# A change to a kernel

A Trainium2 kernel in Tile. Each change is traced through the code before it is run; then its result is given, and at the end why.

## The inputs

From the reference program:

~~~python
D_MODEL = 1024
BATCH = 1
SEQ = 256
DEPTH = 2
CTX_LEN = 256
GRID_W = 64
HEAD_DIM = 64
ROPE_THETA = 10000.0
EPS = 1e-6
Q_BLOCK = 128
N_BRANCH = 4
BRANCH_WIDTH = 256
A_HEADS = 4
A_KV_HEADS = 2
B_HEADS = 4
B_Q_RANK = 256
B_KV_RANK = 128
B_NOPE = 64
B_ROPE = 32
B_V = 64
C_HEADS = 4
C_KV_HEADS = 2
WINDOW = 128
WIN_BLOCK = 128
POOL_WINDOWS = (2, 4, 8, 16)
POOL_GROUPS = 4
POOL_DIM = 64
D_FF = ((8 * D_MODEL + 3 * 256 - 1) // (3 * 256)) * 256
IN_SPLITS = (A_HEADS * HEAD_DIM, A_KV_HEADS * HEAD_DIM, A_KV_HEADS * HEAD_DIM,
             B_Q_RANK, B_KV_RANK, B_ROPE,
             C_HEADS * HEAD_DIM, C_KV_HEADS * HEAD_DIM, C_KV_HEADS * HEAD_DIM,
             POOL_GROUPS * POOL_DIM, N_BRANCH * D_MODEL)
D_IN = sum(IN_SPLITS)
kernel_name = 'hybrid_prefix_diffusion_block'
_drawn_inputs = setup_inputs
def setup_inputs(seed: int = 0) -> dict:
    key = jax.random.key(seed)
    ks = iter(jax.random.split(key, 32))
    f32 = jnp.float32
    L = DEPTH
    def nrm(shape, fan_in):
        return jax.random.normal(next(ks), shape, f32) * fan_in ** -0.5
    def gain(shape, noise=0.02):
        return 1.0 + noise * jax.random.normal(next(ks), shape, f32)
    return {
        'x': jax.random.normal(next(ks), (BATCH, SEQ, D_MODEL), f32),
        'c': jax.random.normal(next(ks), (BATCH, D_MODEL), f32),
        'ctx': jax.random.normal(next(ks), (BATCH, CTX_LEN, D_MODEL), f32),
        'c_ctx': jax.random.normal(next(ks), (D_MODEL,), f32),
        'ada_w': nrm((L, D_MODEL, 6 * D_MODEL), D_MODEL),
        'ada_b': 0.02 * jax.random.normal(next(ks), (L, 6 * D_MODEL), f32),
        'mix_pre_g': gain((L, D_MODEL)),
        'mix_post_g': gain((L, D_MODEL)),
        'ffn_pre_g': gain((L, D_MODEL)),
        'ffn_post_g': gain((L, D_MODEL)),
        'w_in': nrm((L, D_MODEL, D_IN), D_MODEL),
        'a_qn_g': gain((L, HEAD_DIM)),
        'a_kn_g': gain((L, HEAD_DIM)),
        'b_qa_g': gain((L, B_Q_RANK)),
        'b_kva_g': gain((L, B_KV_RANK)),
        'b_w_qb': nrm((L, B_Q_RANK, B_HEADS * (B_NOPE + B_ROPE)), B_Q_RANK),
        'b_w_kvb': nrm((L, B_KV_RANK, B_HEADS * (B_NOPE + B_V)), B_KV_RANK),
        'c_sink': jax.random.normal(next(ks), (L, C_HEADS), f32),
        'd_w_pool': nrm((L, POOL_GROUPS, POOL_DIM, POOL_DIM), POOL_DIM),
        'd_scale': gain((L, POOL_GROUPS * POOL_DIM), 0.1),
        'w_branch': nrm((L, N_BRANCH, BRANCH_WIDTH, D_MODEL), BRANCH_WIDTH),
        'w_out': nrm((L, D_MODEL, D_MODEL), D_MODEL),
        'w_ffn1': nrm((L, D_MODEL, D_FF), D_MODEL),
        'w_ffn3': nrm((L, D_MODEL, D_FF), D_MODEL),
        'w_ffn2': nrm((L, D_FF, D_MODEL), D_FF),
    }
def setup_inputs(seed=0):
    import zlib
    import numpy as np
    out = dict(_drawn_inputs(seed))
    spreads = {}
    factors = {'mix_pre_g': 3.89,
     'mix_post_g': 3.946,
     'ffn_pre_g': 3.545,
     'ffn_post_g': 4.506,
     'a_qn_g': 8.0,
     'a_kn_g': 8.0,
     'b_qa_g': 8.0,
     'b_kva_g': 8.0,
     'c_sink': 8.0}
    for name, (base, spread) in spreads.items():
        noise = np.random.default_rng([zlib.crc32(name.encode()), seed]).standard_normal(out[name].shape)
        drawn = base * np.exp(spread * noise) if base else spread * noise
        out[name] = jnp.asarray(drawn.astype(out[name].dtype))
    for name, factor in factors.items():
        out[name] = (out[name] * factor).astype(out[name].dtype)
    return out
~~~

## The kernel

This version passes the check below. Parts that the changes do not touch are left out, as marked.

~~~python
from contextlib import ExitStack
import numpy as np
import concourse.bass as bass
import concourse.tile as tile
from concourse import mybir
F = mybir.dt.float32
R = mybir.dt.float32r
BF = mybir.dt.bfloat16
AF = mybir.ActivationFunctionType
ALU = mybir.AluOpType
AX = mybir.AxisListType
D = 1024
NK = 8
LAYERS = 2
D_FF = 2816
NF = D_FF // 128
C_QA, C_KA, C_QBA, C_KVBA, C_QC, C_KC, C_U, C_G = 0, 256, 512, 768, 928, 1184, 1440, 1696
EPS = 1e-6
WB = 8
RB = 4
TB = 2
HB = 3
ZT = 2
PN = 0
OF = 2
FB = 28
GB = 4
PB = 2
FZ = (0, 2, 0, 0, 1)
FILL = (2.0, 1.8)
RATE = (0.3, 0.45, 0.9, 1.0)
CUT = (3, 6)
XPOS = (1, 0)
PUMP = ((0, 20, 2.5, 2.5, 7.5, 15), (15, 0, 30, 20, 2.5, 0))
NEG = -1e30
def shape_tables():
    t = np.arange(256)
    row, col = (t // 64).astype(np.float32), (t % 64).astype(np.float32)
    def rope(rot):
        n = rot // 4
        inv = np.float32(10000.0) ** (-np.arange(n, dtype=np.float32) / np.float32(n))
        ang = np.concatenate([row[:, None] * inv, col[:, None] * inv], axis=-1).astype(np.float32)
        c, s = np.cos(ang).astype(np.float32), np.sin(ang).astype(np.float32)
        return np.concatenate([c, c, -s, s], axis=-1)
    def tok(a):
        return np.ascontiguousarray(a.reshape(2, 128, -1).transpose(1, 0, 2))
    r64, r32 = tok(rope(64)), tok(rope(32))
    pool = np.zeros((4, 256, 256), np.float32)
    for g, w in enumerate((2, 4, 8, 16)):
        for i in range(256):
            a, b = max(i - w // 2, 0), min(i + w - w // 2, 256)
# ... lines 52 to 55 left out
    mask = np.zeros((128, 2, 128), np.float32)
    mask[:, 0][i[None, :] > i[:, None]] = NEG
    mask[:, 1][i[None, :] < i[:, None]] = NEG
    return {"rope64": r64, "rope32": r32, "pool": pool, "mask": mask, "ident": np.eye(128, dtype=np.float32)}
class Backbone:
    def __init__(self, tc, ctx, d):
        self.tc, self.nc, self.d = tc, tc.nc, d
        p = lambda name, bufs=1, **k: ctx.enter_context(tc.tile_pool(name=name, bufs=bufs, **k))
# ... lines 64 to 69 left out
        self.psg = p("psg", 4, space=bass.MemoryType.PSUM)
        self.psa = p("psa", 4, space=bass.MemoryType.PSUM)
        self.H = [tuple(self.hp.tile([128, 512], R, tag=f"h{k}{x}", name="h") for x in "hl") for k in range(NK)]
        self.head = {}
    def act(self, out, in_, func=AF.Copy, **k):
        return self.nc.scalar.activation(out, in_, func, **k)
    def tt(self, out, a, b, op):
        return self.nc.vector.tensor_tensor(out=out, in0=a, in1=b, op=op)
    def ts(self, out, a, s1, s2=None, op0=ALU.mult, op1=ALU.add):
        if s2 is None:
            return self.nc.vector.tensor_scalar(out=out, in0=a, scalar1=s1, scalar2=None, op0=op0)
        return self.nc.vector.tensor_scalar(out=out, in0=a, scalar1=s1, scalar2=s2, op0=op0, op1=op1)
    def stt(self, out, a, s, b, op0, op1):
        return self.nc.vector.scalar_tensor_tensor(out=out, in0=a, scalar=s, in1=b, op0=op0, op1=op1)
    def split(self, h, l, src, scale=None):
        if scale is None:
            self.act(h, src)
            self.tt(l, src, h.bitcast(F), ALU.subtract)
        else:
            self.act(h, src, scale=scale)
            self.stt(l, src, scale, h.bitcast(F), ALU.mult, ALU.subtract)
    def sm(self, n, tag):
        return self.small.tile([128, n], F, tag=tag, name=tag)
    def pow_half(self, v, n, tag):
        r = self.sm(n, "r" + tag)
        self.nc.gpsimd.tensor_tensor(out=r, in0=v, in1=self.mhalf[:, 0:n], op=ALU.pow)
        return r
    def rstd(self, ss, n, n_el, tag):
        v = self.sm(n, "v" + tag)
        self.ts(v, ss, 1.0 / n_el, EPS)
        return self.pow_half(v, n, tag)
    def wpair(self):
        return tuple(self.wp.tile([128, 512], R, tag=x, name=x, bufs=WB) for x in ("wh", "wl"))
    def wload(self, src, nk, n, pair=None):
        raw = self.wp.tile([128, 1024], F, tag="raw", name="raw", bufs=RB)
        rv = raw[:, 0:nk * n].rearrange("p (k n) -> p k n", k=nk)
        self.nc.sync.dma_start(rv, src)
        out, step = [], 512 // n
        for k0 in range(0, nk, step):
            m = min(step, nk - k0)
            h, l = (pair or self.wpair)()
            self.split(h[:, 0:m * n], l[:, 0:m * n], rv[:, k0:k0 + m].rearrange("p k n -> p (k n)"))
            out += [(h[:, i * n:(i + 1) * n], l[:, i * n:(i + 1) * n]) for i in range(m)]
            self.tick()
        return out
    def tick(self):
        self.due += self.rate
        while self.due >= 1:
            self.due -= 1
            next(self.bg, None)
    def background(self, g, rate):
        self.bg, self.rate, self.due = g, rate, 0.0
    def wunit(self, w, c0, n, k0=0, nk=NK, pair=None):
        v = w.rearrange("(k p) n -> p k n", p=128)
        out = []
        step = 1024 // n
        for k in range(k0, k0 + nk, step):
            m = min(step, k0 + nk - k)
            out += self.wload(v[:, k:k + m, c0:c0 + n], m, n, pair)
        return out
    def gemm(self, jobs, nk):
        for k in range(nk):
            for ps, lhs, rhs, opens in jobs:
                (ah, al), (bh, bl) = lhs[k], rhs[k]
                mm, last = self.nc.tensor.matmul, k == nk - 1
                mm(ps, ah, bh, start=k == 0 and opens, stop=False, skip_group_check=True)
                mm(ps, ah, bl, start=False, stop=False, skip_group_check=True)
                mm(ps, al, bh, start=False, stop=last, skip_group_check=True)
    def gemm1(self, ps, lhs, rhs):
        self.gemm([(ps, lhs, rhs, True)], len(lhs))
    def tr(self, out, in_):
        k = in_.shape[0]
        self.nc.tensor.transpose(out, in_, self.ident[0:k, 0:k])
    def pg(self):
        return self.psg.tile([128, 512], F, tag="g", name="g")
    def pa(self):
        return self.psa.tile([128, 512], F, tag="a", name="a")
    def setup(self):
        nc, d, c = self.nc, self.d, self.const
        t = lambda shape, name, dt=F: c.tile(shape, dt, name=name, tag=name)
        self.ident = t([128, 128], "ident")
        cin = self.tp.tile([16, 128], F, tag="cin", name="cin")
# ... lines 152 to 155 left out
        ones = self.tp.tile([128, 128], F, tag="ones", name="ones")
# ... lines 157 to 160 left out
        nc.vector.memset(self.mhalf, -0.5)
        ps = self.pa()
        self.tr(ps[:, 0:16], cin)
        th, u = t([128, 16], "silu_t"), t([128, 16], "silu_u")
        self.cs = t([128, 2, 8], "cs")
        self.act(th, ps[:, 0:16], AF.Tanh, scale=0.5)
        self.stt(u, th, 1.0, ps[:, 0:16], ALU.add, ALU.mult)
        self.ts(self.cs.rearrange("p a b -> p (a b)"), u, 0.5)
        nc.vector.reduce_sum(self.quads, self.ident.rearrange("p (q c) -> p c q", q=4), axis=AX.X)
    def vectors(self, l):
        d, c, g = self.d, self.const, self.nc.sync.dma_start
        vin = self.tp.tile([85, 128], F, tag=f"vin{l}", name="vin")
        row = lambda a: a[l].rearrange("(k p) -> k p", p=128)
        at = 0
        for name in ("mix_pre_g", "ffn_pre_g", "ada_b", "d_scale", "b_qa_g", "b_kva_g", "mix_post_g", "ffn_post_g"):
            r = row(d[name])
            g(vin[at:at + r.shape[0]], r)
            at += r.shape[0]
        yield
        ps = self.pa()
        self.tr(ps[:, 0:85], vin)
        col = c.tile([128, 85], F, tag=f"cols{l}", name="cols")
        self.act(col, ps[:, 0:85])
# ... lines 184 to 186 left out
    def tables(self):
        nc, d, c, g = self.nc, self.d, self.const, self.nc.sync.dma_start
        t = lambda shape, name, dt=F: c.tile(shape, dt, name=name, tag=name)
        self.r64, self.r32 = t([128, 2, 128], "r64"), t([128, 2, 64], "r32")
        g(self.r64, d["rope64"])
        g(self.r32, d["rope32"])
        mf = self.tp.tile([128, 2, 128], F, tag="mf", name="mf")
        g(mf, d["mask"])
        self.mask, self.identb = t([128, 2, 128], "mask", BF), t([128, 128], "identb", BF)
        nc.vector.tensor_copy(self.mask, mf)
        nc.vector.tensor_copy(self.identb, self.ident)
    def layer_consts(self, l):
        nc, d, c = self.nc, self.d, self.const
        t = lambda shape, name, dt=F: c.tile(shape, dt, name=name, tag=name)
        g = nc.gpsimd.dma_start
        gk = t([128, 2, 64], "gk")
        g(gk[:, 0], d["a_qn_g"][l].partition_broadcast(128))
        g(gk[:, 1], d["a_kn_g"][l].partition_broadcast(128))
        self.gk = gk
        self.rg = t([128, 2, 2, 128], "rg")
        for tt in range(2):
            self.tt(self.rg[:, tt, :, 0:64], gk, self.r64[:, tt:tt + 1, 0:64].to_broadcast([128, 2, 64]), ALU.mult)
            for a, b in ((0, 32), (32, 0)):
                self.tt(self.rg[:, tt, :, 64 + a:96 + a], gk[:, :, b:b + 32],
                        self.r64[:, tt:tt + 1, 64 + a:96 + a].to_broadcast([128, 2, 32]), ALU.mult)
        self.sink, self.nsink = t([128, 4], "sink"), t([128, 4], "nsink")
        g(self.sink, d["c_sink"][l].partition_broadcast(128))
        self.ts(self.nsink, self.sink, -1.0)
        wpl = t([128, 2, 128], "wpl")
        nc.vector.memset(wpl, 0.0)
        for i in range(4):
            o = 64 * (i % 2)
            g(wpl[o:o + 64, i // 2, o:o + 64], d["d_w_pool"][l, i])
        self.wpl = wpl
    def ada_first(self, load, vec):
        w = self.d["ada_w"][0].rearrange("(k p) n -> p k n", p=128)
        raw = {}
        for h in range(2):
            for k in range(0, NK, 2):
                for j in range(2):
                    t = self.tp.tile([128, 2, 512], F, tag="ada", name="ada", bufs=16)
# ... lines 228 to 233 left out
        for j in range(2):
            for s in range(2):
                self.mod[0, j, s] = self.const.tile([128, NK], F, tag=f"ada0{j}{s}", name="adac")
        def add(j, h, x, y):
            c = slice(4 * h, 4 * h + 4)
            for s in range(2):
                o = self.mod[0, j, s][:, c]
                self.tt(o, x[:, :, s], o if y is None else y[:, c], ALU.add)
        v = self.vsums()
        for h in range(2):
            cut = (CUT[h], 0)
            ps = [self.pg() for j in range(2)]
            acc = [self.ap_.tile([128, 512], F, tag="acc", name="acc", bufs=2) for s in range(2)]
# ... lines 247 to 260 left out
            for j in range(2):
                row = self.tp.tile([128, 512], F, tag="row", name="row", bufs=4)
                self.act(row[0:2], ps[j][0:2])
                x = pv[:, 8 + 8 * j:16 + 8 * j].rearrange("p (k s) -> p k s", s=2)
                for k in range(4):
                    self.tr(x[:, k], row[0:2, k * 128:(k + 1) * 128])
                add(j, h, x, self.cols[0]["ada"][:, NK:2 * NK] if j else None)
            yield
    def vsums(self):
        return self.small.tile([128, 2, 32], F, tag="vsum", name="vsum", bufs=2)
    def ada_step(self, acc, raw, s, k, first):
        if k == 0:
            first(acc, raw, self.cs[:, s, 0:1])
        else:
            self.stt(acc, raw, self.cs[:, s, k:k + 1], acc, ALU.mult, ALU.add)
    def quad_sums(self, v, acc, tr):
        self.nc.vector.transpose(tr, acc)
        self.nc.vector.reduce_sum(v, tr.rearrange("p (a b) -> p a b", b=32), axis=AX.X)
    def fold_quads(self, ps, v):
        n = v.shape[1] * v.shape[2] // 4
        for i in range(4):
            self.nc.tensor.matmul(ps[32 * i:32 * i + 32, 0:n], self.quads,
                                  v.rearrange("p s (k i) -> p i s k", i=4)[:, i], start=True, stop=True)
    def ada_cols(self, l, j, streams):
        out = {s: self.const.tile([128, NK], F, tag=f"ada{l}{j}{s}", name="adac") for s in streams}
# ... lines 286 to 288 left out
        def load(h, k):
            raw = self.wp.tile([128, 1024], F, tag="raw", name="araw", bufs=RB)
            c = slice(j * D + h * 512, j * D + h * 512 + 512)
            self.nc.sync.dma_start(raw.rearrange("p (k n) -> p k n", k=2), w[:, k:k + 2, c])
            return raw
        pairs = [(h, k) for h in range(2) for k in range(0, NK, 2)][1:]
        ahead = load(0, 0)
        yield
        for h in range(2):
            acc = {s: self.ap_.tile([128, 512], F, tag="acc", name="acc", bufs=2) for s in streams}
            for k in range(NK):
                if k % 2 == 0:
                    raw = ahead
                x = raw[:, k % 2 * 512:k % 2 * 512 + 512]
                for s in streams:
                    self.ada_step(acc[s], x, s, k, lambda o, x, c: self.act(o, x, scale=c))
                if k % 2 and pairs:
                    ahead = load(*pairs.pop(0))
                if k < NK - 1:
                    yield
            for i, s in enumerate(streams):
                self.quad_sums(v[:, s, 16 * h:16 * h + 16], acc[s], raw[:, i * 512:i * 512 + 512])
            yield
        yield
        ps = self.pa()
        self.fold_quads(ps, v[:, streams[0]:streams[-1] + 1])
        for i, s in enumerate(streams):
            self.tt(out[s], ps[:, 8 * i:8 * i + 8], self.cols[l]["ada"][:, j * NK:j * NK + 8], ALU.add)
    def ab(self, l, which, s, cs=(slice(0, NK),)):
        o = {"mix": 0, "ffn": 3}[which]
        sc = self.mod[l, o + 1, s]
        for c in cs:
            self.stt(sc[:, c], sc[:, c], 1.0, self.cols[l][which][:, c], ALU.add, ALU.mult)
        return sc, self.mod[l, o, s]
    def gate_rows(self, l, which, streams, bank):
        out = {}
        j, post = {"mix": (2, "mixp"), "ffn": (5, "ffnp")}[which]
        for s in streams:
            g = out[s] = self.tp.tile([128, D], F, tag="G", name="G", bufs=2)
            col = self.mod[l, j, s]
            self.tt(col, col, self.cols[l][post], ALU.mult)
            parts = [self.small.tile([128, NK], dt, tag="gc" + n, name="gc" + n) for dt, n in ((R, "h"), (R, "l"))]
            self.split(parts[0], parts[1], col)
            for h in range(2):
                ps = bank()
                for i, p in enumerate(parts):
                    dg = self.wp.tile([128, 512], R, tag="wl" if i else "wh", name="dg", bufs=WB)
                    for k in range(4):
                        o, c = dg[:, k * 128:(k + 1) * 128], p[:, 4 * h + k:4 * h + k + 1].bitcast(F)
                        if i:
                            self.act(o, self.ident, scale=c)
                        else:
                            self.ts(o, self.ident, c)
                    self.nc.tensor.matmul(ps, self.onesr, dg, start=i == 0, stop=i == 1)
                self.act(g[:, h * 512:h * 512 + 512], ps)
        return out
    def normed(self, x, ss, out):
        v = self.sm(1, "vn")
        self.ts(v, ss[:, 0:1], ss[:, 1:2], EPS, ALU.add, ALU.add)
        r = self.pow_half(v, 1, "n")
        for h in range(2):
            c = slice(h * 512, h * 512 + 512)
            self.ts(out[:, c], x[:, c], r)
    def turn_in(self, t, x, pss, ks):
        for k in ks:
            if k not in pss:
                pss[k] = self.pa()
            for i in range(2):
                o = i * 256 + t * 128
                self.tr(pss[k][:, o:o + 128], x[:, (k + i) * 128:(k + i + 1) * 128])
    def modulated(self, s, pss, ab, h):
        a, b = ab
        c = slice(s * 256, s * 256 + 256)
        for k, ps in pss.items():
            for i in range(2):
                t = self.tp.tile([128, 256], F, tag="hm", name="hm", bufs=HB)
                src = ps[:, i * 256:(i + 1) * 256]
                sc, bi = a[:, k + i:k + i + 1], b[:, k + i:k + i + 1]
                if i:
                    self.ts(t, src, sc, bi)
                else:
                    self.act(t, src, AF.Identity, scale=sc, bias=bi)
                self.split(h[k + i][0][:, c], h[k + i][1][:, c], t)
    def squares(self, x, junk, tag="ssn"):
        ss = self.sm(2, tag)
        for h in range(2):
            c = slice(h * 512, h * 512 + 512)
            self.act(junk[:, c], x[:, c], AF.Square, scale=1 / 32, accum_out=ss[:, h:h + 1])
        return ss
    def postnorm(self, u, ssp, x, square=True):
        v = self.sm(1, "vp")
        self.ts(v, ssp[:, 0:1], ssp[:, 1:2], EPS, ALU.add, ALU.add)
        r = self.pow_half(v, 1, "p")
        ss = self.sm(2, "ssn")
        for h in range(2):
            c = slice(h * 512, h * 512 + 512)
            self.stt(x[:, c], u[:, c], r, x[:, c], ALU.mult, ALU.add)
            if square:
                self.act(u[:, c], x[:, c], AF.Square, scale=1 / 32, accum_out=ss[:, h:h + 1])
        return ss
    def cols_of(self, h, c):
        return [(a[:, c], b[:, c]) for a, b in h]
    def tok(self, s, t):
        return slice(s * 256 + t * 128, s * 256 + t * 128 + 128)
    def group(self):
        return self.qp.tile([128, 5, 512], R, tag="grp", name="grp", bufs=GB)
    def tok_gemm(self, h, w, n, order, nk):
        out = {}
        for grp in order:
            jobs = []
            for s in grp:
                ps = self.pg()
                for t in range(2):
                    out[s, t] = ps[:, 256 * t:256 * t + n]
                    jobs.append((out[s, t], self.cols_of(h, self.tok(s, t)), w, t == 0))
            self.gemm(jobs, nk)
        return out
    def wide_gemm(self, h, w, nk, tiles, bank):
        pss = {k: bank() for k in tiles}
        self.gemm([(ps, self.cols_of(h, self.tok(*k)), w, True) for k, ps in pss.items()], nk)
        return pss
    def last_gemm(self, h, w, nk, tiles, evac, chain, turn):
        for i, k in enumerate(tiles):
            ps = self.pg()
            self.gemm([(ps, self.cols_of(h, self.tok(*k)), w, True)], nk)
            evac(1, {k: ps})
            chain(k)
            if 0 < i < 3:
                turn(tiles[i - 1])
        return [lambda k=k: turn(k) for k in tiles[min(2, len(tiles) - 1):]]
    def z_unit(self, l, c0, n, hs, streams):
        w = self.wunit(self.d["w_in"][l], c0, n)
        return self.tok_gemm(hs, w, n, [streams], NK).items()
    def put_v(self, grps, s, t, ps):
        o = (2 * s + t) * 128
        for g, grp in enumerate(grps):
            v = grp[:, 4, o:o + 128]
            self.split(v[:, 0:64], v[:, 64:128], ps[:, g])
    def z_gqa(self, l, kind, cq, hs, qs):
        zq = {(s, t): self.qp.tile([128, 6, 64], F, tag="zq", name="zq", bufs=4) for s in (0, 1) for t in range(2)}
        for (s, t), ps in self.head.pop("q", None) or self.z_unit(l, cq, 256, hs, qs):
            self.act(zq[s, t][:, 0:4].rearrange("p a b -> p (a b)"), ps)
        yield FZ[3]
# ... lines 432 to 434 left out
        for (s, t), ps in self.z_unit(l, cq + 256, 256, hs, (0, 1)):
            z = zq[s, t]
            self.act(z[:, 4:6].rearrange("p a b -> p (a b)"), ps[:, 0:128])
            self.put_v(grps, s, t, ps[:, 128:256].rearrange("p (g d) -> p g d", g=2))
            h0 = 0 if s in qs else 4
            zz = z[:, h0:6]
            n = 6 - h0
            if kind == "A":
                sq = self.qp.tile([128, 6, 64], F, tag="zt", name="zsq", bufs=ZT)
                self.tt(sq[:, 0:n], zz, zz, ALU.mult)
                ss = self.sm(8, "ssq")
                self.nc.vector.reduce_sum(ss[:, 0:n], sq[:, 0:n], axis=AX.X)
                r = self.rstd(ss[:, 0:n], n, 64, "q")
                self.tt(zz, zz, r.unsqueeze(2).to_broadcast([128, n, 64]), ALU.mult)
                if s == 1:
                    for a, b, j in ((h0, 4, 0), (4, 6, 1)):
                        if b > a:
                            self.tt(z[:, a:b], z[:, a:b], self.gk[:, j:j + 1].to_broadcast([128, b - a, 64]), ALU.mult)
            if s == 0:
                parts = ((0, 4, self.rg[:, t, 0:1]), (4, 6, self.rg[:, t, 1:2])) if kind == "A" else ((0, 6, self.r64[:, t:t + 1]),)
                self.rope(z, parts, 64)
            yield FZ[4]
# ... lines 457 to 459 left out
        pss = {}
# ... lines 461 to 476 left out
    def rope(self, z, parts, n):
        h = n // 2
        t2 = self.qp.tile([128, 6, 64], F, tag="zt", name="zt", bufs=ZT)
        for a, b, tab in parts:
            w = b - a
            bc = lambda x, m: x.to_broadcast([128, w, m])
            self.tt(t2[:, a:b, 0:h], z[:, a:b, h:n], bc(tab[:, :, n:n + h], h), ALU.mult)
            self.tt(t2[:, a:b, h:n], z[:, a:b, 0:h], bc(tab[:, :, n + h:2 * n], h), ALU.mult)
            self.tt(z[:, a:b, 0:n], z[:, a:b, 0:n], bc(tab[:, :, 0:n], n), ALU.mult)
        a, b = parts[0][0], parts[-1][1]
        self.tt(z[:, a:b, 0:n], z[:, a:b, 0:n], t2[:, a:b, 0:n], ALU.add)
    def scores(self, kind, grp, a, qc, kc):
        if kind == "B":
            q = lambda i: grp[0:96, i, qc]
            k = lambda i: grp[0:96, 2 + i, kc]
            return [(q(0), k(0)), (q(0), k(1)), (q(1), k(0))]
        return [(grp[:, a, qc], grp[:, 2, kc]), (grp[:, a, qc], grp[:, 3, kc])]
    def soft(self, kind, grp, a, head, s, qt):
        nc = self.nc
        scale = 96 ** -0.5 if kind == "B" else 0.125
        kc = slice(256, 512) if s else slice(0, 512)
        nk = kc.stop - kc.start
        ps = self.pa()
# ... lines 500 to 512 left out
        p = self.qp.tile([128, 512], F, tag="p", name="p", bufs=PB)[:, 0:nk]
# ... lines 514 to 526 left out
    def attend(self, kind, heads, ot, streams):
# ... lines 528 to 530 left out
        def turn(u, p):
            i, s, qt = u
            nkt = p.shape[1] // 128
            if qt == 0:
                self.pt = [self.qp.tile([128, 4, 256], R, tag=n, name=n, bufs=2) for n in ("pth", "ptl")]
            ps = self.pa()
            for k in range(nkt):
                self.tr(ps[:, k * 128:(k + 1) * 128], p[:, k * 128:(k + 1) * 128])
            w = slice(qt * 128, qt * 128 + 128)
            self.split(self.pt[0][:, 0:nkt, w], self.pt[1][:, 0:nkt, w], ps[:, 0:nkt * 128].rearrange("p (k q) -> p k q", q=128))
            return self.pt
        def values(u, pt):
# ... lines 543 to 552 left out
            if e == 0:
                f[s] = self.qp.tile([128, 256], F, tag="of", name="of", bufs=OF)
# ... lines 555 to 560 left out
        ps = {}
# ... lines 562 to 577 left out
    def o_tiles(self):
        return [self.qp.tile([128, 2, 512], R, tag="o", name="o", bufs=4) for _ in range(2)]
    def z_mla(self, l, hs, qs):
# ... lines 581 to 586 left out
        raw = self.wp.tile([128, 1024], F, tag="raw", name="raw", bufs=RB)
# ... lines 588 to 594 left out
        raw = self.wp.tile([128, 1024], F, tag="raw", name="raw", bufs=RB)
# ... lines 596 to 601 left out
        kvl = self.qp.tile([128, 512], R, tag="kvl", name="kvl")
        qT = [(qT4[:, 0], qT4[:, 1]), (qT4[:, 2], qT4[:, 3]), (qT4[:, 4], kvl)]
        def latents(ps, s, t, parts):
            m = len(parts)
            ss = self.sm(2, "ssl")
            for i, (o, n, _, _) in enumerate(parts):
                sq = self.qp.tile([128, 256], F, tag="zt", name="lsq", bufs=ZT)
# ... lines 609 to 613 left out
            for i, (o, n, slot, gains) in enumerate(parts):
                y = self.qp.tile([128, 256], F, tag="of", name="zl", bufs=OF)
# ... lines 616 to 622 left out
        pss = {(s, t): self.pg() for s in both for t in range(2)}
# ... lines 624 to 627 left out
        for (s, t), ps in pss.items():
            latents(ps, s, t, [(256, 128, 2, cols["kva"])] + ([(0, 256, 0, cols["qa"])] if s in qs else []))
            z = zr[s, t] = self.qp.tile([128, 5, 32], F, tag="zr", name="zr", bufs=4)
# ... lines 631 to 644 left out
        self.mla = wq, wk, lat, zr
    def qk_mla(self, pair, qs):
        wq, wk, lat, zr = self.mla
        grps = [self.group() for _ in range(2)]
# ... lines 649 to 668 left out
        ps = self.pa()
# ... lines 670 to 675 left out
    def z_pool(self, l, hs, streams):
        band = self.qp.tile([128, 5, 512], F, tag="grp", name="band", bufs=GB)
        bv = band.rearrange("p a b -> p (a b)")[:, 0:2048].rearrange("p (g t n) -> p g t n", g=4, t=2)
        self.nc.gpsimd.dma_start(bv, self.d["pool"])
        u = {}
        for (s, t), ps in self.head.pop("u", None) or self.tok_gemm(hs, self.first_w, 256, [streams], NK).items():
            u[s, t] = self.qp.tile([128, 256], F, tag="zq", name="u", bufs=4)
            self.act(u[s, t], ps)
        self.u = u, bv
    def pool(self, l, streams, ot):
        nc = self.nc
        u, bv = self.u
        for s in streams:
            c = slice(s * 256, s * 256 + 256)
            for pair in range(2):
# ... lines 691 to 696 left out
                pm = self.qp.tile([128, 256], F, tag="of", name="pm", bufs=OF)
# ... lines 698 to 701 left out
    def gates(self, l, b, hs, streams, ot, m, first, mT):
        n = 256 * len(streams)
        ns = [(x[:, 0:n], y[:, 0:n]) for x, y in hs]
        on = [(ot[0][:, k, 0:n], ot[1][:, k, 0:n]) for k in range(2)]
        fs = lambda w, f: [(x[:, f * 128:f * 128 + 128], y[:, f * 128:f * 128 + 128]) for x, y in w]
        for cb in range(4):
# ... lines 708 to 712 left out
            for f in range(2):
                th.append(self.qp.tile([128, 512], F, tag="th", name="th", bufs=TB)[:, 0:n])
# ... lines 715 to 730 left out
    def mixer(self, l, xs, hs, streams):
        tc = self.tc
        with ExitStack() as st:
            self.qp = self.tp = st.enter_context(tc.tile_pool(name=f"mix{l}", bufs=1))
            ots = {}
            n = 256 * len(streams)
            m, mT = [], []
            def fill():
                for j, (b, name) in enumerate(((3, "D"), (0, "A"), (1, "B"), (2, "C"))):
                    while name not in done:
                        yield None
                    if not m:
                        t = [self.mp.tile([128, D], F, tag="m", name="m", bufs=4) for _ in range(NK * n // D)]
                        m.extend(t[f * n // D][:, f * n % D:f * n % D + n] for f in range(NK))
                    if j == 3:
                        mT.extend(self.H)
                    yield from self.gates(l, b, hs, streams, ots[name], m, j == 0, mT if j == 3 else None)
                    spent.add(name)
            done, spent, gen, left = set(), set(), fill(), [0.0]
            def run(main):
                for t in main:
                    left[0] += t
                    while left[0] > 0:
                        c = next(gen)
                        if c is None:
                            break
                        left[0] -= c
            def o_tiles(after):
                while after not in spent:
                    left[0] -= next(gen)
                return self.o_tiles()
            def drain(g):
                for _ in g:
                    pass
            def heads(grps, hs_):
                return [(grps[h // 2], h % 2, h) for h in hs_]
            def pump(t):
                run([t])
            P = PUMP[l]
# ... lines 770 to 773 left out
            self.pool(l, streams, ots["D"])
            done.add("D")
            pump(P[0])
            mla = self.z_mla(l, hs, streams)
# ... lines 778 to 781 left out
            pump(P[2])
            self.rate = RATE[1]
            run(self.attend("A", heads(ga, range(4)), ots["A"], streams))
            done.add("A")
            b0 = self.qk_mla(0, streams)
            pump(P[3])
# ... lines 788 to 792 left out
            run(self.attend("B", b1, ots["B"], streams))
            done.add("B")
            gc = self.qk_gqa(streams)
            pump(P[5])
            ots["C"] = o_tiles("A")
            run(self.attend("C", heads(gc, range(4)), ots["C"], streams))
            done.add("C")
            self.rate = RATE[2]
            drain(gen)
        with ExitStack() as st:
            self.tp = st.enter_context(tc.tile_pool(name=f"out{l}", bufs=1))
            while (l, 3, 0) not in self.mod:
                next(self.bg)
            g1 = self.gate_rows(l, "mix", streams, self.pg)
            tiles = [(s, t) for s in streams for t in range(2)]
            ys = {k: self.tp.tile([128, D], F, tag="y", name="y", bufs=4) for k in tiles}
            ssp = {k: self.sm(2, "sspp") for k in tiles}
            tps = {s: {} for s in streams}
            def evac(cb, pss):
                c = slice(cb * 512, cb * 512 + 512)
                for k, ps in pss.items():
                    sq = self.tp.tile([128, 512], F, tag="sq2", name="sq2", bufs=2)
                    self.act(sq, ps, AF.Square, scale=1 / 32, accum_out=ssp[k][:, cb:cb + 1])
                    self.tt(ys[k][:, c], ps, g1[k[0]][:, c], ALU.mult)
            def chain(k):
                x = xs[k[0]][k[1]]
                self.normed(x, self.postnorm(ys[k], ssp[k], x), ys[k])
            def turn(k):
                s, t = k
                self.turn_in(t, ys[k], tps[s], range(0, NK, 2))
                if t == 1:
                    self.modulated(s, tps[s], ab2[s], self.H)
            pair = lambda: tuple(self.tp.tile([128, 512], R, tag="o" + x, name="o" + x, bufs=NK) for x in "hl")
            evac(0, self.wide_gemm(mT, self.wunit(self.d["w_out"][l], 0, 512), NK, tiles, self.pa))
            w = self.wunit(self.d["w_out"][l], 512, 512, pair=pair)
            drain(self.bg)
            ab2 = {s: self.ab(l, "ffn", s) for s in streams}
            if l == 0:
                for s in streams:
                    xs[s] = self.load_x(s)
            left = self.last_gemm(mT, w, NK, tiles, evac, chain, turn)
            self.ffn_head(l, streams, left)
    def ffn_head(self, l, streams, left):
        if len(streams) == 1:
            left.pop(0)()
            return
        us = [self.wunit(self.d[n][l], 0, 256) for n in ("w_ffn1", "w_ffn3")]
        pss = [[self.pg() for _ in range(2)] for _ in us]
        for s in streams:
            c = slice(s * 256, s * 256 + 256)
            for w, ps in zip(us, pss):
                self.gemm([(ps[f][:, c], self.cols_of(w, slice(f * 128, f * 128 + 128)), self.cols_of(self.H, c), s == 0)
                           for f in range(2)], NK)
                if left:
                    left.pop(0)()
        self.head["ffn"] = pss
    def mixer_head(self, l, streams, left):
        for x, c in (("u", C_U), ("q", C_QA)):
            self.head[x] = self.z_unit(l, c, 256, self.H, streams)
            if left:
                left.pop(0)()
    def load_x(self, s, queue=None):
        src = self.d["ctx" if s else "x"][0]
        out = []
        for t in range(2):
            x = self.mp.tile([128, D], F, tag="m", name="x", bufs=4)
            (queue or self.nc.gpsimd).dma_start(x, src[t * 128:(t + 1) * 128])
            out.append(x)
        return out
    def ffn(self, l, xs, streams, after, turn, then, square=True):
        tc = self.tc
        n = 256 * len(streams)
        w1, w3, w2 = self.d["w_ffn1"][l], self.d["w_ffn3"][l], self.d["w_ffn2"][l]
        st = ExitStack()
        fp = self.tp = st.enter_context(tc.tile_pool(name=f"ffn{l}", bufs=1))
        g2 = None
        tiles = [(s, t) for s in streams for t in range(2)]
        ys = {k: fp.tile([128, D], F, tag="y", name="y", bufs=4) for k in tiles}
        ssp = {k: self.sm(2, "sspp") for k in tiles}
        hn = self.cols_of(self.H, slice(0, n))
        fs = lambda w, f: [(x[:, f * 128:f * 128 + 128], y[:, f * 128:f * 128 + 128]) for x, y in w]
        pair = lambda: tuple(fp.tile([128, 512], R, tag="G2", name="g2", bufs=FB) for _ in range(2))
        head = self.head.pop("ffn", None)
        half = NF // 2
        for f0 in (0, half):
            G = []
            for fb in range(f0, f0 + half, 2):
                nf = min(2, f0 + half - fb)
                for j, w in enumerate((w1, w3)):
                    if fb == 0 and head:
                        ps = head[j]
                    else:
                        wu = self.wunit(w, fb * 128, nf * 128)
                        ps = [self.pg()[:, 0:n] for _ in range(nf)]
                        self.gemm([(ps[f], fs(wu, f), hn, True) for f in range(nf)], NK)
                    if w is w1:
                        ths = []
                        for f in range(nf):
                            th = fp.tile([128, 512], F, tag="th", name="th", bufs=TB)[:, 0:n]
                            self.act(th, ps[f], AF.Tanh, scale=0.5)
                            self.stt(th, th, 1.0, ps[f], ALU.add, ALU.mult)
                            ths.append(th)
                for f in range(nf):
                    self.stt(ths[f], ths[f], 0.5, ps[f], ALU.mult, ALU.mult)
                    gh, gl = (x[:, 0:n] for x in pair())
                    self.split(gh, gl, ths[f])
                    G.append((gh, gl))
                if g2 is None and f0:
                    g2 = self.gate_rows(l, "ffn", streams, self.pa)
            def evac(cb, pss):
                c = slice(cb * 512, cb * 512 + 512)
                for k, ps in pss.items():
                    y = ys[k][:, c]
                    if f0 == 0:
                        self.act(y, ps)
                    else:
                        self.tt(y, ps, y, ALU.add)
                        sq = fp.tile([128, 512], F, tag="sq2", name="sq2", bufs=2)
                        self.act(sq, y, AF.Square, scale=1 / 32, accum_out=ssp[k][:, cb:cb + 1])
                        self.tt(y, y, g2[k[0]][:, c], ALU.mult)
            for cb in range(1 if f0 else 2):
                evac(cb, self.wide_gemm(G, self.wunit(w2, cb * 512, 512, f0, half), half, tiles, self.pg if cb else self.pa))
        spare = [self.wpair] * WB + [pair] * (half - WB)
        w = self.wunit(w2, 512, 512, half, half, pair=lambda: spare.pop(0)())
        for _ in self.bg:
            pass
        def chain(k):
            after(k, ys[k], self.postnorm(ys[k], ssp[k], xs[k[0]][k[1]], square))
        then(self.last_gemm(G, w, half, tiles, evac, chain, lambda k: turn(k, ys[k])))
        st.close()
    def run(self):
        tc = self.tc
        self.mod = {}
        xs, both = {}, (0, 1)
        def ada_all(l, js, streams):
            for j in js:
                yield from self.ada_cols(l, j, streams)
        self.background(iter(()), 0)
        with tc.tile_pool(name="start", bufs=1) as self.tp:
            self.setup()
            self.cols = {}
            vec = [self.vectors(l) for l in range(LAYERS)]
            tmp = {s: [self.tp.tile([128, D], F, tag="xs", name="xs", bufs=4) for _ in range(2)] for s in both}
            first = self.ada_first(lambda: xs.update({s: self.load_x(s, self.nc.sync) for s in both}), vec[0])
            next(first)
            for s in both:
# ... lines 939 to 941 left out
            for h in range(2):
                for s in both:
                    ab = self.ab(0, "mix", s, (slice(4 * h, 4 * h + 4),))
                    pss = {}
                    for t in range(2):
                        self.turn_in(t, tmp[s][t], pss, (4 * h, 4 * h + 2))
                    self.modulated(s, pss, ab, self.H)
                if not h:
                    self.first_w = self.wunit(self.d["w_in"][0], C_U, 256)
            self.tables()
            self.layer_consts(0)
            for _ in vec[1]:
                pass
        self.background(ada_all(0, (2, 3, 4), both), RATE[0])
        self.mixer(0, xs, self.H, both)
        tps = {s: {} for s in both}
        def after(k, y, ss):
            self.normed(xs[k[0]][k[1]], ss, y)
        def turn(k, y):
            s, t = k
            self.turn_in(t, y, tps[s], range(0, NK, 2))
            if t == 1:
                self.modulated(s, tps[s], self.ab(1, "mix", s), self.H)
        def steps():
            yield from ada_all(0, (5,), both)
            yield from ada_all(1, (0, 1), both)
            yield from ada_all(1, (2, 3, 4), (0,))
        self.background(steps(), RATE[3])
        self.ffn(0, xs, both, after, turn, lambda left: self.mixer_head(1, (0,), left))
        self.layer_consts(1)
        self.mixer(1, xs, self.H, (0,))
        self.background(ada_all(1, (5,), (0,)), RATE[3])
        def store(k, y, ss):
            s, t = k
            for h in range(2):
                c = slice(h * 512, h * 512 + 512)
                self.nc.sync.dma_start(self.d["out"][0, t * 128:(t + 1) * 128, c], xs[s][t][:, c])
        self.ffn(1, xs, (0,), store, lambda k, y: None, lambda left: None, square=False)
_INS = ['x', 'c', 'ctx', 'c_ctx', 'ada_w', 'ada_b', 'mix_pre_g', 'mix_post_g', 'ffn_pre_g', 'ffn_post_g',
        'w_in', 'a_qn_g', 'a_kn_g', 'b_qa_g', 'b_kva_g', 'b_w_qb', 'b_w_kvb', 'c_sink', 'd_w_pool', 'd_scale',
        'w_branch', 'w_out', 'w_ffn1', 'w_ffn3', 'w_ffn2']
def build(shapes):
    import concourse.bacc as bacc
    nc = bacc.Bacc("TRN2", target_bir_lowering=False, num_devices=1)
    d = {n: nc.dram_tensor(f"in_{n}_dram", s, F, kind="ExternalInput").ap() for n, s in shapes.items()}
    d["out"] = nc.dram_tensor("out_0_dram", (1, 256, D), F, kind="ExternalOutput").ap()
    with tile.TileContext(nc) as tc, ExitStack() as ctx:
        Backbone(tc, ctx, d).run()
    return nc
def kernel(**inputs):
    from concourse.bass_utils import run_bass_kernel_spmd
    arrays = {n: np.ascontiguousarray(inputs[n]) for n in _INS}
    arrays.update(shape_tables())
    nc = build({n: a.shape for n, a in arrays.items()})
    r = run_bass_kernel_spmd(nc, [{f"in_{n}_dram": a for n, a in arrays.items()}], core_ids=[0])
    return r.results[0]["out_0_dram"]
~~~

## The check

Each version is built for the chip and then run in the instruction-level simulator with its race detector on. The run must end, and the outputs must be finite and agree with the reference within bounds. A version can fail by a data race, a semaphore race, a deadlock, NaN or inf, wrong values, a read of memory that it has not written, or a refusal by the build. The simulator fills memory that was never written with NaN and refuses most reads of bytes that still belong to an earlier tile. Tile gives a tile its slot at its first write; tiles of one tag take their slots in the order in which the code first writes them, while other ready work may be reordered; a deadlock over slots is found when the kernel is built.

## Change 1, to the kernel above

~~~diff
--- before.py
+++ after.py
@@ -28,7 +28,7 @@
 PB = 2
 FZ = (0, 2, 0, 0, 1)
 FILL = (2.0, 1.8)
-RATE = (0.3, 0.45, 0.9, 1.0)
+RATE = (0.3, 0.45, 0.9, 1.0, 0.5)
 CUT = (3, 6)
 XPOS = (1, 0)
 PUMP = ((0, 20, 2.5, 2.5, 7.5, 15), (15, 0, 30, 20, 2.5, 0))
@@ -127,8 +127,10 @@
             m = min(step, k0 + nk - k)
             out += self.wload(v[:, k:k + m, c0:c0 + n], m, n, pair)
         return out
-    def gemm(self, jobs, nk):
+    def gemm(self, jobs, nk, at=None, then=None):
         for k in range(nk):
+            if k == at:
+                then()
             for ps, lhs, rhs, opens in jobs:
                 (ah, al), (bh, bl) = lhs[k], rhs[k]
                 mm, last = self.nc.tensor.matmul, k == nk - 1
@@ -356,13 +358,13 @@
             for i in range(2):
                 o = i * 256 + t * 128
                 self.tr(pss[k][:, o:o + 128], x[:, (k + i) * 128:(k + i + 1) * 128])
-    def modulated(self, s, pss, ab, h):
+    def modulated(self, s, pss, ab, h, tok=slice(0, 256)):
         a, b = ab
-        c = slice(s * 256, s * 256 + 256)
+        c = slice(s * 256 + tok.start, s * 256 + tok.stop)
         for k, ps in pss.items():
             for i in range(2):
-                t = self.tp.tile([128, 256], F, tag="hm", name="hm", bufs=HB)
-                src = ps[:, i * 256:(i + 1) * 256]
+                t = self.tp.tile([128, 256], F, tag="hm", name="hm", bufs=HB)[:, tok]
+                src = ps[:, i * 256 + tok.start:i * 256 + tok.stop]
                 sc, bi = a[:, k + i:k + i + 1], b[:, k + i:k + i + 1]
                 if i:
                     self.ts(t, src, sc, bi)
@@ -820,22 +822,48 @@
             def turn(k):
                 s, t = k
                 self.turn_in(t, ys[k], tps[s], range(0, NK, 2))
-                if t == 1:
+                if len(streams) == 1:
+                    self.modulated(s, tps[s], ab2[s], self.H, slice(t * 128, t * 128 + 128))
+                elif t == 1:
                     self.modulated(s, tps[s], ab2[s], self.H)
             pair = lambda: tuple(self.tp.tile([128, 512], R, tag="o" + x, name="o" + x, bufs=NK) for x in "hl")
-            evac(0, self.wide_gemm(mT, self.wunit(self.d["w_out"][l], 0, 512), NK, tiles, self.pa))
-            w = self.wunit(self.d["w_out"][l], 512, 512, pair=pair)
+            wo = self.d["w_out"][l]
+            if l == 0:
+                evac(0, self.wide_gemm(mT, self.wunit(wo, 0, 512), NK, tiles, self.pa))
+                w = self.wunit(wo, 512, 512, pair=pair)
+            else:
+                ws = [[], []]
+                for k in range(0, NK, 2):
+                    for cb in range(2):
+                        ws[cb] += self.wunit(wo, cb * 512, 512, k, 2, self.wpair if k < 4 else pair)
             drain(self.bg)
             ab2 = {s: self.ab(l, "ffn", s) for s in streams}
             if l == 0:
                 for s in streams:
                     xs[s] = self.load_x(s)
-            left = self.last_gemm(mT, w, NK, tiles, evac, chain, turn)
-            self.ffn_head(l, streams, left)
+                self.ffn_head(l, streams, self.last_gemm(mT, w, NK, tiles, evac, chain, turn))
+            else:
+                for t in range(2):
+                    pss = [self.pg() for _ in range(2)]
+                    lhs = self.cols_of(mT, self.tok(0, t))
+                    self.gemm([(pss[cb], lhs, ws[cb], True) for cb in range(2)], NK, 6 if t else None, lambda: turn((0, 0)))
+                    for cb in range(2):
+                        evac(cb, {(0, t): pss[cb]})
+                    chain((0, t))
+                self.tok_head(l, turn, pair)
+    def tok_head(self, l, turn, pair):
+        ws = [self.wunit(self.d["w_ffn1"][l], 0, 512), self.wunit(self.d["w_ffn3"][l], 0, 512, pair=pair)]
+        out = []
+        for t in range(2):
+            out.append([])
+            for w in ws:
+                ps = self.pg()
+                self.gemm1(ps, self.cols_of(self.H, self.tok(0, t)), w)
+                out[t].append(ps)
+            if t == 0:
+                turn((0, 1))
+        self.head["tok"] = out
     def ffn_head(self, l, streams, left):
-        if len(streams) == 1:
-            left.pop(0)()
-            return
         us = [self.wunit(self.d[n][l], 0, 256) for n in ("w_ffn1", "w_ffn3")]
         pss = [[self.pg() for _ in range(2)] for _ in us]
         for s in streams:
@@ -874,17 +902,37 @@
         pair = lambda: tuple(fp.tile([128, 512], R, tag="G2", name="g2", bufs=FB) for _ in range(2))
         head = self.head.pop("ffn", None)
         half = NF // 2
+        tok = []
+        for t, (a, b) in enumerate(self.head.pop("tok", ())):
+            th = fp.tile([128, 512], F, tag="tok", name="tok", bufs=2)
+            self.act(th, a, AF.Tanh, scale=0.5)
+            self.stt(th, th, 1.0, a, ALU.add, ALU.mult)
+            self.stt(th, th, 0.5, b, ALU.mult, ALU.mult)
+            tok.append(th)
+        def turn_tok():
+            gs = [[x.rearrange("p (f n) -> p f n", f=2) for x in pair()] for _ in range(2)]
+            for t, th in enumerate(tok):
+                ps = self.pa()
+                c = slice(t * 128, t * 128 + 128)
+                for f in range(4):
+                    self.tr(ps[:, f * 128:(f + 1) * 128], th[:, f * 128:(f + 1) * 128])
+                for i, (gh, gl) in enumerate(gs):
+                    self.split(gh[:, :, c], gl[:, :, c], ps[:, i * 256:i * 256 + 256].rearrange("p (f n) -> p f n", f=2))
+            return [(gh[:, f], gl[:, f]) for gh, gl in gs for f in range(2)]
         for f0 in (0, half):
             G = []
-            for fb in range(f0, f0 + half, 2):
+            for fb in range(4 if tok and not f0 else f0, f0 + half, 2):
                 nf = min(2, f0 + half - fb)
                 for j, w in enumerate((w1, w3)):
                     if fb == 0 and head:
                         ps = head[j]
                     else:
                         wu = self.wunit(w, fb * 128, nf * 128)
-                        ps = [self.pg()[:, 0:n] for _ in range(nf)]
+                        bank = self.pa if tok and fb == 4 and not j else self.pg
+                        ps = [bank()[:, 0:n] for _ in range(nf)]
                         self.gemm([(ps[f], fs(wu, f), hn, True) for f in range(nf)], NK)
+                    if tok and not f0 and not G:
+                        G += turn_tok()
                     if w is w1:
                         ths = []
                         for f in range(nf):
@@ -970,7 +1018,7 @@
         self.ffn(0, xs, both, after, turn, lambda left: self.mixer_head(1, (0,), left))
         self.layer_consts(1)
         self.mixer(1, xs, self.H, (0,))
-        self.background(ada_all(1, (5,), (0,)), RATE[3])
+        self.background(ada_all(1, (5,), (0,)), RATE[4])
         def store(k, y, ss):
             s, t = k
             for h in range(2):
~~~

### Trace

1. The diff, hunk by hunk.
- `RATE` gains a fifth entry, 0.5.
- `gemm` gains `at`/`then`, a callback before trip k.
- `modulated` gains `tok`: it slices the `hm` tile, the PSUM source and the columns of `h`.
- `turn` in the mixer does half a stream at a time when there is one stream.
- For l=1 the `w_out` loads interleave both column blocks (tags wh/wl and oh/ol), with two `pg` banks per token tile and `turn((0, 0))` inside the second gemm.
- `tok_head` is new: w_ffn1 and w_ffn3 columns 0:512, four `pg` banks, `self.head["tok"]`.
- `ffn_head` loses its one-stream branch.
- `ffn` gains tag `tok` (2 x 2 KiB), `turn_tok`, a start at fb=4, and `pa` banks for fb=4, j=0.
- The last background runs at `RATE[4]`.

2. Weight slots for l=1. `self.wunit(wo, cb * 512, 512, k, 2, ...)` has step 2, so it makes one `wload` of m=2, n=512, filling raw 0:1024. Inside, the step is 1, giving two pairs. k=0,2 with two blocks makes 8 pairs from `wpair` (WB=8). k=4,6 makes 8 pairs from `pair` (bufs=NK=8). Does anything older hold wh/wl? `gate_rows` puts `dg` there, and its matmuls are emitted earlier. `ws[cb]` ends with k=0..7 in order, so `rhs[k]` matches `mT[k]`.

3. Banks in the l=1 loop. t=0 takes two `pg`, t=1 two more: four of four. Each job has its own bank and `opens` True, so no start flag clears another group's bits. `evac(cb, {(0, t): pss[cb]})` writes `ssp[k][:, cb:cb+1]` and `ys[k][:, c]` for both cb before `chain` reads them. At t=0 `at` is None, and k never equals it.

4. H against mT. `mT.extend(self.H)` makes these the same tiles. `turn((0, 0))` runs at k=6 of the t=1 gemm and writes `h[k+i][..][:, 0:128]`, including tiles 6 and 7, which that gemm has yet to read. Is live data destroyed? The remaining matmuls read `self.tok(0, 1)` = 128:256; columns 0:128 were read by the t=0 gemm, emitted before. Disjoint bytes, with the WAR on 0:128 in program order. Even if the dependency were kept per whole tile, matmul k=6 would wait for writes that rest only on earlier instructions: no cycle.

5. Transposes in the middle of a group. `turn_in` takes four `pa` banks, k=0,2,4,6; the open groups are in `pg`. Other `pa` holders: the background is drained before, and the attention banks belong to earlier code. The transposes read `ys[(0,0)]`, finished by `chain((0,0))`.

6. Half-stream modulation. t=0 writes PSUM columns 0:128 and 256:384; `src = ps[:, i*256 + 0 : i*256 + 128]` reads just those. t=1 writes 128:256 and 384:512 and reads those. The t=1 transposes hit banks already read by ScalarE and VectorE. As the Trainium skill's PSUM page states, a first_mm write clears bits and not data, and collisions go by bank and quadrant; Tile serialises same-bank pairs of two engines. `hm[:, tok]` is written before `split` reads the same slice. `ab2` is computed once, outside `turn`, so halving does not apply the +1 twice.

7. `tok_head`. w_ffn1 needs 8 `wpair` slots, freed by the t=1 gemm; w_ffn3 needs 8 oh/ol slots, freed likewise. Both predecessors are emitted earlier. The t=0 products read H 0:128, written in step 6; `turn((0, 1))` fills 128:256 before the t=1 products. The four `pg` banks wait on `evac` reads, all earlier. Ticks find an exhausted generator, and `next(self.bg, None)` tolerates that. The call sits inside the `with`, so the oh/ol pool is still open.

8. Entering `ffn(1)`. All four `pg` banks are live; the `tok` loop reads a and b: tanh, (tanh+1)·a, times 0.5·b. That is silu(a)·b, with one PSUM input per VectorE instruction. It precedes every new `pg`. For l=0, `tok` is empty, so every new branch reduces to the former one.

9. First trip, fb=4, j=0: `bank` is `pa`, two banks, kept until the `ths` loop. `turn_tok` takes two more: four of four. Does the background ask for a fifth here? One `ada_cols` needs 1 + 8 + 8 + 1 printed yields, so its `pa` comes at the 19th `next`; the left-out lines 286 to 288 precede the first printed load, and the tail is printed. At 0.5 that is tick 38. fb=4,6,8 give 4 ticks per unit, 24; fb=10 (nf=1) gives 4; total 28. Tick 38 falls in the w2 cb=0 load, before `wide_gemm` calls its bank. No clash.

10. Is the slower background done before `gate_rows(l, "ffn", ...)`? Ticks: 28 + 22 (two w2 units of 11) + 8 (fb=11) = 58, hence 29 `next` calls against 19 needed. `mod[1,5,0]` has its values. Its raw tiles live longer, but only `raw` and `ahead` at once, leaving two of RB=4 for weights; allocation is from a free pool, so the loads keep moving.

11. `turn_tok` layout. `th` is [token, 512 features]; transpose f puts features f·128.. on partitions and tokens in PSUM f·128... `gh` is viewed (f=2, n=256); `gh[:, :, c]` is [128,2,128] and the source [128,2,128]. Both t values cover n=0:256 before use. The 3-D bitcast in `split` has the form used in `turn` of `attend`. The output is R, written by ScalarE and VectorE, from PSUM. The list order gives f=0,1,2,3.

12. Count of G for f0=0: 4 + 2 + 2 + 2 + 1 = 11, matching `half` and w2 rows 0..10. `not G` is true only at fb=4, j=0, so no second insertion. G2 tiles: 4 + 14 = 18 of 28. In the second half 22 + 2·3 = 28 exactly; the first half's tiles are released by its two wide gemms, emitted before any slot of theirs is needed again.

13. Space. ffn1 printed tags: G2 56, y 16, G 8, th 4, sq2 4, tok 4 = 92 KiB; it has no hm. The `start` pool already holds at least ada 64, xs 16, row 8, hm 3 and about 3 more of small tiles: 94 KiB beside the same long-lived pools. So the new 4 KiB does not set the peak.

14. Weighing. The left-out parts of the mixer and gates are untouched. No step reached a fault. The riskiest new access is the write of H columns 0:128 while the t=1 gemm still reads the same tiles; `lhs = self.cols_of(mT, self.tok(0, t))` closes it, as the remaining reads are 128:256. Next is the `pa` count of four at fb=4, closed by tick 38. The forecast is that the version passes.

Verdict before the run: it passes the check (chance of passing: 92 in 100).

### Result

The version passed the check. It also gave the right result on a Trainium2 chip.

## Why change 1 passed

A near version deadlocked:

~~~text
DeadlockException: Deadlock detected!
Tile th_12511 (needed by I-12512, InstActivation from kernel.py::75) is waiting for a slot of tag 'th' (without tag= or offset=, a tile's tag is its name) of pool 'ffn1' (bufs=2); all of that tag's slots are held by th_12401, th_12405.
Tile g_12636 (needed by I-12638, InstMatmult from kernel.py::135) is waiting for a slot of tag 'g' (without tag= or offset=, a tile's tag is its name) of pool 'psg' (bufs=4); all of that tag's slots are held by g_12439, g_12440, g_12545, g_12546.
[cut]
~~~

From that version to this one (the hunks that bear on the fault; 5 others are left out):

~~~diff
--- before.py
+++ after.py
@@ -904,5 +905,5 @@
         tok = []
         for t, (a, b) in enumerate(self.head.pop("tok", ())):
-            th = fp.tile([128, 512], F, tag="th", name="th", bufs=TB)
+            th = fp.tile([128, 512], F, tag="tok", name="tok", bufs=2)
             self.act(th, a, AF.Tanh, scale=0.5)
             self.stt(th, th, 1.0, a, ALU.add, ALU.mult)
@@ -928,7 +929,8 @@
                     else:
                         wu = self.wunit(w, fb * 128, nf * 128)
-                        ps = [self.pg()[:, 0:n] for _ in range(nf)]
+                        bank = self.pa if tok and fb == 4 and not j else self.pg
+                        ps = [bank()[:, 0:n] for _ in range(nf)]
                         self.gemm([(ps[f], fs(wu, f), hn, True) for f in range(nf)], NK)
-                    if tok and not G:
+                    if tok and not f0 and not G:
                         G += turn_tok()
                     if w is w1:
~~~

The easiest place to break is the lifetime of the two token-major tiles that `ffn` makes from `self.head["tok"]`. They live until the last `turn_tok()` transposes them.

`G = []` is run again for the second half, so `not G` is true once more at fb=11. In the near version `if tok and not G` therefore called `turn_tok()` again there. Both tiles, then of tag `th` with TB=2, had to survive the whole first half. The first `th` of fb=4 could get no slot: the message has th_12511 waiting while th_12401 and th_12405 hold the tag. The third bank pair of the loop, the one after the w1 and w3 pairs of fb=4, then backs up too, with g_12636 behind g_12439, g_12440, g_12545 and g_12546. That th_12401 and th_12405 are the token tiles is likely, from the counts; the message does not say so.

Here `if tok and not f0 and not G` makes fb=4, j=0 the last reader, before the first `th` is written. `tag="tok"` with bufs=2 also takes these tiles out of the `th` rotation.

The separate tag alone would leave the second call, putting four extra entries at the front of G, so the half-1 gemms would use wrong operands (not run). The rule is from the message and the code: a slot is free only after its tile's last use, here the last reader.

The trace in hindsight. The forecast was right. Steps 11 and 12 decided it, with layout and G count right: 4 + 2 + 2 + 2 + 1 = 11.

Step 12 is false in "`not G` is true only at fb=4, j=0": `G = []` makes it true again at fb=11, for j=0 and j=1 alike; `not f0` stops the call. That term was never weighed, and no step set the lifetime of the `tok` tiles against the `th` slots. The other counts recompute: 28, tick 38, 58 ticks, 29 calls, 28 G2 tiles, 92 KiB.

Step 9 touches left-out lines 286 to 288. The result settles the doubts about slots and about writing H columns 0:128 in mid-gemm, and the chip run agrees.

To carry over. When a tile made before a loop is consumed inside it under a guard on a list that is reset each outer pass, find every pass where the guard is true again, and count that tag's slots up to the last one.
